# A change to a kernel

A Trainium2 kernel in Tile for eight cores. Each change is traced through the code before it is run; then its result is given, and at the end why.

## The inputs

From the reference program:

~~~python
D_MODEL = 2048
BATCH = 1
SEQ = 512
DEPTH = 1
CHUNK = 64
EPS = 1e-6
POOL_WINDOWS = (2, 4, 8, 16)
POOL_GROUPS = len(POOL_WINDOWS)
POOL_WIDTH = D_MODEL // 4
POOL_GC = POOL_WIDTH // POOL_GROUPS
CONV_WIDTH = D_MODEL // 4
CONV_K = 3
ATTN_HEADS = 8
HEAD_DIM = D_MODEL // 16
ATTN_WIDTH = ATTN_HEADS * HEAD_DIM
IDX_HEADS = 8
IDX_DIM = 64
TOPK_MAX = 256
QBLOCK = 128
N_BRANCH = 3
D_FF = 4 * D_MODEL
COL_SIZES = (
    POOL_WIDTH,
    CONV_WIDTH,
    CONV_WIDTH,
    CONV_WIDTH,
    ATTN_WIDTH,
    ATTN_WIDTH,
    ATTN_WIDTH,
    IDX_HEADS * IDX_DIM,
    IDX_DIM,
    IDX_HEADS,
    N_BRANCH * D_MODEL,
)
IN_WIDTH = sum(COL_SIZES)
kernel_name = "hybrid_pool_conv_dsa_block"
_drawn_inputs = setup_float32
def setup_float32(seed: int = 0) -> dict:
    key = jax.random.key(0)
    ks = jax.random.split(key, 16)
    f32 = jnp.float32
    def nrm(k, shape, fan_in):
        return jax.random.normal(k, shape, f32) * (fan_in ** -0.5)
    return {
        "x": jax.random.normal(ks[0], (BATCH, SEQ, D_MODEL), f32),
        "norm1": 1.0 + 0.02 * jax.random.normal(ks[1], (DEPTH, D_MODEL), f32),
        "w_in": nrm(ks[2], (DEPTH, D_MODEL, IN_WIDTH), D_MODEL),
        "pool_w": nrm(ks[3], (DEPTH, POOL_GROUPS, POOL_GC, POOL_GC), POOL_GC),
        "pool_scale": 1.0 + 0.02 * jax.random.normal(ks[4], (DEPTH, POOL_WIDTH), f32),
        "conv_w": nrm(ks[5], (DEPTH, CONV_K, CONV_WIDTH), CONV_K),
        "q_gain": 1.0 + 0.02 * jax.random.normal(ks[6], (DEPTH, HEAD_DIM), f32),
        "k_gain": 1.0 + 0.02 * jax.random.normal(ks[7], (DEPTH, HEAD_DIM), f32),
        "w_pool_out": nrm(ks[8], (DEPTH, POOL_WIDTH, D_MODEL), POOL_WIDTH),
        "w_conv_out": nrm(ks[9], (DEPTH, CONV_WIDTH, D_MODEL), CONV_WIDTH),
        "w_attn_out": nrm(ks[10], (DEPTH, ATTN_WIDTH, D_MODEL), ATTN_WIDTH),
        "w_o": nrm(ks[11], (DEPTH, D_MODEL, D_MODEL), D_MODEL),
        "norm2": 1.0 + 0.02 * jax.random.normal(ks[12], (DEPTH, D_MODEL), f32),
        "w_ff1": nrm(ks[13], (DEPTH, D_MODEL, D_FF), D_MODEL),
        "w_ff2": nrm(ks[14], (DEPTH, D_FF, D_MODEL), D_FF),
    }
def setup_float32(seed=0):
    import zlib
    import numpy as np
    out = dict(_drawn_inputs(seed))
    spreads = {}
    factors = {'pool_scale': 7.006, 'q_gain': 8.0, 'k_gain': 8.0, 'norm2': 3.559}
    for name, (base, spread) in spreads.items():
        noise = np.random.default_rng([zlib.crc32(name.encode()), seed]).standard_normal(out[name].shape)
        drawn = base * np.exp(spread * noise) if base else spread * noise
        out[name] = __import__('jax').numpy.asarray(drawn.astype(out[name].dtype))
    for name, factor in factors.items():
        out[name] = (out[name] * factor).astype(out[name].dtype)
    return out
def setup_inputs():
    return {k: jnp.asarray(v).astype(jnp.bfloat16) for k, v in setup_float32(0).items()}
~~~

## The kernel

This version passes the check below.

~~~python
from concourse import bass, mybir
A8 = ("core_a", "core_b", "hbm")
BF = mybir.dt.bfloat16
F32 = mybir.dt.float32
ACT = mybir.ActivationFunctionType
OP = mybir.AluOpType
AX = mybir.AxisListType
EPS = 1e-6
NEG = -1.0e30
MARK = -3.0e38
def input_shard_spec():
    return {
        "norm2": (None, A8),
        "conv_w": (None, None, A8),
        "w_pool_out": (None, None, A8),
        "w_conv_out": (None, None, A8),
        "w_attn_out": (None, None, A8),
        "w_o": (None, None, A8),
        "w_ff1": (None, None, A8),
        "w_ff2": (None, None, A8),
    }
class Regions:
    def __init__(self, pool):
        self.pool = pool
        self.top = 0
        self.n = 0
    def region(self, size):
        off = self.top
        self.top += (size + 31) // 32 * 32
        return off
    def tile(self, name, shape, dt, off=None):
        n = mybir.dt.size(dt)
        for s in shape[1:]:
            n *= s
        if off is None:
            off = self.region(n)
        self.n += 1
        return self.pool.tile(shape, dt, name=f"{name}_{self.n}", offset=off)
class Cursor:
    def __init__(self, reg, base, size):
        self.reg, self.base, self.end, self.cur = reg, base, base + size, base
    def tile(self, name, shape, dt):
        n = mybir.dt.size(dt)
        for s in shape[1:]:
            n *= s
        off = self.cur
        self.cur += (n + 31) // 32 * 32
        assert self.cur <= self.end, (name, self.cur, self.end)
        return self.reg.tile(name, shape, dt, off)
def kernel(tc, ins, outs):
    nc = tc.nc
    V, S, G, P, SY = nc.vector, nc.scalar, nc.gpsimd, nc.tensor, nc.sync
    G8 = [list(range(8))]
    x, win, out = ins["x"], ins["w_in"], outs[0]
    import contextlib
    stack = contextlib.ExitStack()
    with stack:
        mem = stack.enter_context(tc.sbuf_pool(name="mem", bufs=1))
        cst = stack.enter_context(tc.sbuf_pool(name="cst", bufs=1))
        psm = stack.enter_context(tc.psum_pool(name="psm", bufs=1))
        drm = stack.enter_context(tc.tile_pool(name="drm", bufs=1, space=bass.MemoryType.DRAM))
        R = Regions(mem)
        r1 = R.region(33280)
        r2 = R.region(32768)
        r3 = R.region(16512)
        r4 = R.region(16384)
        r5 = R.region(24576)
        r6 = R.region(18752)
        r7 = R.region(8192)
        rdb = R.region(8192)
        rc = R.region(8192)
        rgate = R.region(6144)
        rwao = R.region(4096)
        def ps(shape, dt=F32, tag="mm", bufs=4):
            return psm.tile(shape, dt, name=tag, tag=tag, bufs=bufs)
        stack.enter_context(tc.manual_schedule(engines={mybir.EngineType.PE, mybir.EngineType.Pool, mybir.EngineType.DVE, mybir.EngineType.Activation}))
        hist = []
        def load(dst, src, depth=3):
            i = SY.dma_start(out=dst, in_=src)
            if len(hist) >= depth:
                tc.add_manual_dep(
                    i.ins,
                    hist[-depth].ins.name,
                    mybir.DependencyInfo(mybir.DependencyClass.Sync, mybir.DependencyReason.DATA),
                    reason="pace",
                )
            hist.append(i)
            return i
        c6 = Cursor(R, r6, 18752)
        xo = c6.tile("xo", [128, 2048], BF)
        junk = c6.tile("junk", [128, 2048], BF)
        t32 = c6.tile("t32", [128, 16, 64], F32)
        xhl = c6.tile("xhl", [128, 16, 128], BF)
        pidx = c6.tile("pidx", [128, 584], F32)
        gtmp = [r6 + 16384, r6 + 17408]
        pr1 = cst.tile([16, 128], BF, name="pr1")
        S.dma_start(out=pr1[:], in_=ins["norm1"][0].rearrange("(k p) -> k p", p=128))
        prow = cst.tile([11, 128], BF, name="prow")
        xs = R.tile("xs", [128, 4, 2048], BF, r3)
        def load_x(t):
            load(xs[:, t, :], x[0, t * 128 : (t + 1) * 128, :], depth=5)
        wg = R.tile("wg", [128, 16, 768], BF, r5)
        pid_s = SY.partition_id()
        def load_gate(b):
            for q in range(2):
                load(
                    wg[:, 8 * q : 8 * q + 8, b * 256 : (b + 1) * 256],
                    win[0, 1024 * q : 1024 * q + 1024, bass.ds(5704 + b * 2048 + pid_s * 256, 256)].rearrange(
                        "(k p) c -> p k c", p=128
                    ),
                    depth=4,
                )
        load_x(0)
        load_x(1)
        load_gate(0)
        load_x(2)
        load_x(3)
        xown = x[0].rearrange("(t q) d -> t q d", q=128)[:, bass.ds(pid_s * 16, 16), :]
        for half in range(2):
            load(xo[half * 64 : half * 64 + 64, :], xown, depth=4)
        c1 = Cursor(R, r1, 33280)
        widx = c1.tile("widx", [128, 16, 584], BF)
        wqkv = c1.tile("wqkv", [128, 16, 384], BF)
        work = c1.tile("work", [80, 512], F32)
        wu = R.tile("wu", [128, 16, 256], BF, r7)
        c2 = Cursor(R, r2, 24576)
        for k in range(4):
            load(
                widx[:, 4 * k : 4 * k + 4, :],
                win[0, 512 * k : 512 * k + 512, 5120:5704].rearrange("(k p) c -> p k c", p=128),
            )
        load_gate(1)
        pw = c2.tile("pw", [128, 4, 128], BF)
        load(pw[:], ins["pool_w"][0].rearrange("g c d -> c g d"))
        wpo = c2.tile("wpo", [128, 4, 256], BF)
        load(wpo[:], ins["w_pool_out"][0].rearrange("(g p) c -> p g c", p=128))
        for b in range(3):
            for q in range(2):
                load(
                    wqkv[:, 8 * q : 8 * q + 8, b * 128 : (b + 1) * 128],
                    win[0, 1024 * q : 1024 * q + 1024, bass.ds(2048 + b * 1024 + pid_s * 128, 128)].rearrange(
                        "(k p) c -> p k c", p=128
                    ),
                )
        for b, base in enumerate((512, 0, 1024, 1536)):
            load(
                wu[:, :, b * 64 : (b + 1) * 64],
                win[0, :, bass.ds(base + pid_s * 64, 64)].rearrange("(k p) c -> p k c", p=128),
            )
        load_gate(2)
        wco = R.tile("wco", [128, 4, 256], BF)
        for s in range(4):
            load(
                wco[:, s, :],
                ins["w_conv_out"][0].rearrange("(i s p) c -> s i p c", i=8, p=16)[s],
            )
        wao = R.tile("wao", [128, 8, 256], BF, rwao)
        ogo = R.region(8192)
        wo = R.tile("wo", [128, 16, 256], BF, ogo)
        xres = R.tile("xres", [128, 4, 256], BF)
        warm = cst.tile([1, 1], F32, name="warm")
        V.memset(warm[:], 0.0)
        S.activation(warm[:], warm[:], ACT.Tanh)
        zb = R.tile("zb", [128, 128], BF, rgate + 3072)
        V.memset(zb[:], 0.0)
        pz = ps([128, 128])
        def spin(n):
            for _ in range(n):
                P.matmul(pz[:], zb[:], zb[:], start=True, stop=True)
        spin(40)
        id32 = cst.tile([128, 128], F32, name="id32")
        ones32 = cst.tile([128, 128], F32, name="ones32")
        V.memset(ones32[:], 1.0)
        V.memset(prow[:], 0.0)
        G.affine_select(
            out=id32[:], in_=ones32[:], pattern=[[-1, 128]], compare_op=OP.is_equal, fill=0.0, base=0, channel_multiplier=1
        )
        S.dma_start(out=prow[0:2, :], in_=ins["norm2"][0].rearrange("(k p) -> k p", p=128))
        S.dma_start(out=prow[2:6, :], in_=ins["pool_scale"][0].rearrange("(k p) -> k p", p=128))
        S.dma_start(out=prow[6:7, :], in_=ins["q_gain"][:, :])
        S.dma_start(out=prow[7:8, :], in_=ins["k_gain"][:, :])
        S.dma_start(out=prow[8:11, 0:64], in_=ins["conv_w"][0])
        idb = cst.tile([128, 128], BF, name="idb")
        V.tensor_copy(idb[:], id32[:])
        mhalf = cst.tile([128, 1], F32, name="mhalf")
        G.memset(mhalf[:], -0.5)
        s2 = cst.tile([128, 64], F32, name="s2")
        V.tensor_add(s2[:], id32[:, 0:64], id32[:, 64:128])
        mp = cst.tile([128, 16], F32, name="mp")
        V.tensor_reduce(out=mp[:], in_=id32[:].rearrange("k (a p) -> k p a", p=16), axis=AX.X, op=OP.add)
        tsel8 = cst.tile([128, 8], F32, name="tsel8")
        V.tensor_reduce(out=tsel8[:], in_=id32[:].rearrange("k (a p) -> k a p", p=16), axis=AX.X, op=OP.add)
        tsel = cst.tile([128, 4], F32, name="tsel")
        V.tensor_add(tsel[:], tsel8[:, 0:4], tsel8[:, 4:8])
        pid_v = V.partition_id()
        zt = cst.tile([16, 128], F32, name="zt")
        G.memset(zt[:, 0:64], NEG)
        G.memset(zt[:, 64:128], 0.0)
        m0 = cst.tile([128, 128], BF, name="m0")
        G.memset(m0[:], 0.0)
        G.memset(m0[0:64, 64:128], -1.0)
        oneb = cst.tile([128, 1], BF, name="oneb")
        G.memset(oneb[:], 1.0)
        iot = R.tile("iot", [128, 128], F32, rgate)
        diff = R.tile("diff", [128, 256], F32, rgate + 512)
        bnd = R.tile("bnd", [128, 256], F32, rgate + 1536)
        bfs = R.tile("bfs", [128, 128], F32, rgate + 2560)
        G.iota(iot[:], pattern=[[1, 128]], base=1, channel_multiplier=0, allow_small_or_imprecise_dtypes=True)
        G.iota(diff[:], pattern=[[1, 256]], base=0, channel_multiplier=-1, allow_small_or_imprecise_dtypes=True)
        wtab = cst.tile([128, 4, 2], F32, name="wtab")
        for g, w in enumerate((2, 4, 8, 16)):
            G.memset(wtab[:, g, 0:1], float(w))
            G.memset(wtab[:, g, 1:2], 1.0 / w)
        wsel = cst.tile([128, 2], F32, name="wsel")
        bhi = cst.tile([128, 384], BF, name="bhi")
        blo = cst.tile([128, 128], BF, name="blo")
        def make_band():
            V.tensor_copy(wsel[:], wtab[:, bass.ds(pid_v // 2, 1), :].rearrange("p o c -> p (o c)"))
            V.tensor_scalar(bnd[:], diff[:], wsel[:, 0:1], None, OP.is_lt)
            V.scalar_tensor_tensor(bnd[:], diff[:], 0.0, bnd[:], OP.is_ge, OP.mult)
            G.tensor_scalar(bfs[:], iot[:], wsel[:, 0:1], None, OP.min)
            V.scalar_tensor_tensor(bhi[:, 0:128], bnd[:, 0:128], wsel[:, 1:2], id32[:], OP.mult, OP.subtract)
            V.tensor_scalar(bhi[:, 128:256], bnd[:, 128:256], wsel[:, 1:2], None, OP.mult)
            V.reciprocal(bfs[:], bfs[:])
        def make_band_first():
            V.tensor_tensor(bfs[:], bfs[:], bnd[:, 0:128], OP.mult)
            V.tensor_tensor(bfs[:], bfs[:], id32[:], OP.subtract)
            V.tensor_copy(bhi[:, 256:384], bfs[:])
            V.tensor_tensor(blo[:], bfs[:], bhi[:, 256:384], OP.subtract)
        make_band()
        n1t = cst.tile([128, 16], F32, name="n1t")
        tpn = ps([128, 16], BF, tag="tp", bufs=2)
        P.transpose(tpn[:], pr1[:], idb[0:16, 0:16])
        V.tensor_copy(n1t[:], tpn[:])
        n1 = n1t[:]
        ssq = cst.tile([128, 5], F32, name="ssq")
        rst = cst.tile([128, 5], F32, name="rst")
        def rstd(i, src):
            S.activation(junk[:], src, ACT.Square, accum_out=ssq[:, i : i + 1])
            G.tensor_scalar(rst[:, i : i + 1], ssq[:, i : i + 1], 1.0 / 2048, EPS, OP.mult, OP.add)
            G.tensor_tensor(rst[:, i : i + 1], rst[:, i : i + 1], mhalf[:], OP.pow)
        xT = R.tile("xT", [128, 16, 512], BF, r4)
        rbc = R.tile("rbc", [128, 512], F32)
        prb = ps([128, 512], F32, tag="at", bufs=2)
        def x_part(t, kk, act=False):
            tp = ps([128, 8, 128], BF) if act else ps([128, 8, 128], BF, tag="tp", bufs=2)
            for k8 in range(8):
                k = kk * 8 + k8
                P.transpose(tp[:, k8, :], xs[:, t, k * 128 : (k + 1) * 128], idb[:])
            if act:
                for k8 in range(8):
                    k = kk * 8 + k8
                    S.activation(xT[:, k, t * 128 : (t + 1) * 128], tp[:, k8, :], ACT.Copy, scale=n1t[:, k : k + 1])
            else:
                V.tensor_tensor(
                    xT[:, kk * 8 : kk * 8 + 8, t * 128 : (t + 1) * 128],
                    tp[:],
                    n1[:, kk * 8 : kk * 8 + 8].unsqueeze(2).to_broadcast([128, 8, 128]),
                    OP.mult,
                )
        def x_stat(h):
            for t in (2 * h, 2 * h + 1):
                dg = cst.tile([128, 128], F32, name="dg", bufs=2)
                V.tensor_scalar(dg[:], id32[:], rst[:, t : t + 1], None, OP.mult)
                P.matmul(prb[:, t * 128 : (t + 1) * 128], ones32[:], dg[:], start=True, stop=True)
            S.copy(rbc[:, h * 256 : h * 256 + 256], prb[:, h * 256 : h * 256 + 256])
        def gate_mm(i, h, hooks=None):
            pg = ps([128, 256])
            hs = slice(h * 256, h * 256 + 256)
            for k in range(16):
                P.matmul(pg[:], wg[:, k, i * 128 : (i + 1) * 128], xT[:, k, hs], start=(k == 0), stop=(k == 15))
                if hooks and k in hooks:
                    hooks[k]()
            def evac():
                if i < 2:
                    gt = cst.tile([128, 256], F32, name="gte", bufs=2)
                else:
                    gt = R.tile("gt", [128, 256], F32, gtmp[i % 2])
                V.tensor_tensor(gt[:], pg[:], rbc[:, hs], OP.mult)
                S.activation(gates[i][:, hs], gt[:], ACT.Tanh, scale=0.5)
            return evac
        gates = [R.tile("gate", [128, 512], BF) for i in range(2)]
        x_part(0, 0)
        rstd(0, xs[:, 0, :])
        x_part(0, 1, act=True)
        spin(8)
        x_part(1, 0)
        rstd(1, xs[:, 1, :])
        x_part(1, 1)
        spin(20)
        make_band_first()
        g00 = gate_mm(0, 0, {11: lambda: (x_part(2, 0), rstd(2, xs[:, 2, :]), x_part(2, 1))})
        g10 = gate_mm(1, 0, {6: lambda: x_part(3, 1, act=True), 11: lambda: x_part(3, 0)})
        tpo = ps([128, 16, 64], BF, tag="tp", bufs=2)
        for k in range(16):
            P.transpose(tpo[:, k, :], xo[0:64, k * 128 : (k + 1) * 128], idb[0:64, 0:64])
        x_stat(0)
        V.tensor_tensor(t32[:], tpo[:], n1.unsqueeze(2).to_broadcast([128, 16, 64]), OP.mult)
        g00()
        S.activation(xhl[:, :, 0:64], t32[:], ACT.Copy)
        g10()
        rstd(4, xo[:])
        V.tensor_tensor(xhl[:, :, 64:128], t32[:], xhl[:, :, 0:64], OP.subtract)
        g01 = gate_mm(0, 1)
        V.memset(work[:], NEG)
        prm = cst.tile([128, 11], F32, name="prm")
        tpp = ps([128, 11], BF, tag="tp", bufs=2)
        P.transpose(tpp[:], prow[:], idb[0:11, 0:11])
        V.tensor_copy(prm[:], tpp[:])
        qg = cst.tile([128, 1], F32, name="qg")
        V.tensor_scalar(qg[:], prm[:, 6:7], 128.0 ** -0.5, None, OP.mult)
        s2r = cst.tile([128, 64], F32, name="s2r")
        V.tensor_scalar(s2r[:], s2[:], rst[:, 4:5], None, OP.mult)
        rstd(3, xs[:, 3, :])
        g11 = gate_mm(1, 1)
        kir = c2.tile("kir", [64, 8, 64], F32)
        c3 = Cursor(R, r2 + 24576, 8192)
        mkr = [None] + [c3.tile("mkr", [128, 128 * (t + 1)], BF) for t in range(1, 4)]
        mko = c3.tile("mko", [80, 512], BF)
        dr = R.tile("dr", [128, 4, 512], BF, rdb)
        br = R.tile("br", [128, 4, 512], BF, rdb + 4096)
        cr = [R.tile("cr", [128, 8, 256], BF, rc + 4096 * h) for h in range(2)]
        cc = None
        def bcast(sem, dst, src, **kw):
            inc = cc.remote_dma_broadcast_einops(dst, src, remote_sem=cc.sems[sem], **kw)
            cc.wait_inc(cc.sems[sem], inc, acquire=[dst])
        with tc.collective(
            replica_groups=G8,
            shared_outs=[kir[:], dr[:], br[:], cr[0][:], cr[1][:]] + [mkr[t][:] for t in range(1, 4)],
            sems=8,
        ) as cc:
            pq = ps([128, 512])
            pk = ps([128, 72], tag="at", bufs=2)
            pki = ps([64, 64], tag="at", bufs=2)
            def idx_q(k):
                P.matmul(pq[:], xhl[:, k, :], widx[:, k, 0:512], start=(k == 0), stop=(k == 15))
            def idx_k(k):
                P.matmul(pk[:], xhl[:, k, :], widx[:, k, 512:584], start=(k == 0), stop=(k == 15))
            for k in range(8):
                idx_k(k)
            for k in range(6):
                idx_q(k)
            for k in range(8, 12):
                idx_k(k)
            for k in range(6, 8):
                idx_q(k)
            for k in range(12, 16):
                idx_k(k)
            V.tensor_copy(pidx[:, 512:584], pk[:])
            for k in range(8, 11):
                idx_q(k)
            P.matmul(pki[:], pidx[:, 512:576], s2r[:], start=True, stop=True)
            for k in range(11, 16):
                idx_q(k)
            kio = cst.tile([64, 64], F32, name="kio")
            V.tensor_copy(kio[:], pki[:])
            bcast(0, kir[:], kio[:], repeat="R d o -> S d R o")
            wa = c2.tile("wa", [128, 8, 16], F32)
            V.tensor_tensor(
                wa[:],
                pidx[:, 576:584].unsqueeze(2).to_broadcast([128, 8, 16]),
                mp[:].unsqueeze(1).to_broadcast([128, 8, 16]),
                OP.mult,
            )
            x_stat(1)
            V.tensor_copy(pidx[:, 0:256], pq[:, 0:256])
            S.copy(pidx[:, 256:512], pq[:, 256:512])
            g01()
            g11()
            gates.extend(R.tile("gate", [128, 512], BF, rgate + 1024 * i) for i in range(4))
            qiT = c2.tile("qiT", [64, 4, 8, 16], F32)
            wi4 = cst.tile([128, 4], F32, name="wi4")
            def fold_q():
                pqi = ps([64, 8, 64], tag="at", bufs=2)
                for h in range(8):
                    P.matmul(pqi[:, h, :], pidx[:, h * 64 : (h + 1) * 64], s2[:], start=True, stop=True)
                V.tensor_copy(qiT[:].rearrange("d t h p -> d h t p"), pqi[:].rearrange("d h (t p) -> d h t p", p=16))
                pw4 = ps([128, 4], tag="at", bufs=2)
                P.matmul(pw4[:], wa[:].rearrange("k h p -> k (h p)"), tsel[:], start=True, stop=True)
                V.tensor_copy(wi4[:], pw4[:])
            g20 = gate_mm(2, 0, {6: fold_q})
            load(wao[:], ins["w_attn_out"][0].rearrange("(h p) c -> p h c", p=128))
            for q in range(2):
                load(
                    wo[:, 8 * q : 8 * q + 8, :],
                    ins["w_o"][0, 1024 * q : 1024 * q + 1024, :].rearrange("(k p) c -> p k c", p=128),
                )
            load(xres[:], x[0, :, bass.ds(pid_s * 256, 256)].rearrange("(t p) c -> p t c", p=128))
            kiT = c2.tile("kiT", [64, 4, 8, 16], F32)
            V.tensor_copy(kiT[:].rearrange("d t r p -> d r t p"), kir[:].rearrange("d r (t p) -> d r t p", p=16))
            rels = []
            for t in (3, 2, 1):
                n = 128 * (t + 1)
                psc = ps([128, 512])
                P.matmul(
                    psc[:, 0:n],
                    qiT[:, t, :, :].rearrange("d h p -> d (h p)"),
                    kiT[:, 0 : t + 1, :, :].rearrange("d t r p -> d (t r p)"),
                    start=True,
                    stop=True,
                )
                rel = c2.tile("rel", [128, 512], F32)
                V.tensor_scalar(rel[:, 0:n], psc[:, 0:n], 0.0, wi4[:, t : t + 1], OP.max, OP.mult)
                rels.append((t, rel))
            pwT = c2.tile("pwT", [128, 4, 128], BF)
            tpw = ps([128, 4, 128], BF, tag="tp", bufs=2)
            for g in range(4):
                P.transpose(tpw[:, g, :], pw[:, g, :], idb[:])
            for t, rel in rels:
                n = 128 * (t + 1)
                b = 32 * (t - 1)
                pss = ps([16, 512], tag="at", bufs=2)
                P.matmul(pss[:, 0:n], mp[:], rel[:, 0:n], start=True, stop=True)
                S.copy(work[b : b + 16, 0 : n - 64], pss[:, 0 : n - 64])
                V.tensor_tensor(
                    work[b : b + 16, n - 64 : n],
                    pss[:, n - 64 : n],
                    zt[:, bass.ds((pid_v // 4) * 64, 64)],
                    OP.add,
                )
            g20()
            g30 = gate_mm(3, 0)
            for g in range(4):
                S.activation(pwT[:, g, :], tpw[:, g, :], ACT.Copy, scale=prm[:, 2 + g : 3 + g])
            def rounds(n):
                for r in range(n):
                    m8 = cst.tile([80, 8], F32, name="m8", bufs=2)
                    V.max(out=m8[:], in_=work[:])
                    V.match_replace(out=work[:], in_to_replace=m8[:], in_values=work[:], imm_value=MARK)
            rounds(1)
            g30()
            rounds(15)
            V.tensor_scalar(mko[:], work[:], MARK, 1.0, OP.is_equal, OP.subtract)
            qT = R.tile("qT", [128, 512], BF)
            kT = R.tile("kT", [128, 512], BF)
            vv = R.tile("vv", [128, 4, 128], BF)
            uu = R.tile("uu", [128, 4, 64], BF)
            qks = {}
            def qkv_t(t):
                tq = ps([128, 2, 128], F32, tag="tp", bufs=2)
                for i in range(2):
                    P.transpose(tq[:, i, :], qks[t][:, i, :], id32[:])
                S.activation(qT[:, t * 128 : (t + 1) * 128], tq[:, 0, :], ACT.Copy, scale=qg[:])
                S.activation(kT[:, t * 128 : (t + 1) * 128], tq[:, 1, :], ACT.Copy, scale=prm[:, 7:8])
            def qkv(t):
                pp = ps([128, 384])
                for k in range(16):
                    P.matmul(pp[:], xT[:, k, t * 128 : (t + 1) * 128], wqkv[:, k, :], start=(k == 0), stop=(k == 15))
                    if k == 15 and t:
                        qkv_t(t - 1)
                sq2 = cst.tile([128, 2], F32, name="sq2", bufs=2)
                jk = cst.tile([128, 128], BF, name="jk")
                r = rst[:, t : t + 1]
                for i in range(2):
                    S.activation(jk[:], pp[:, i * 128 : (i + 1) * 128], ACT.Square, scale=r, accum_out=sq2[:, i : i + 1])
                S.activation(vv[:, t, :], pp[:, 256:384], ACT.Copy, scale=r)
                G.tensor_scalar(sq2[:], sq2[:], 1.0 / 128, EPS, OP.mult, OP.add)
                G.tensor_tensor(sq2[:], sq2[:], mhalf[:].to_broadcast([128, 2]), OP.pow)
                G.tensor_scalar(sq2[:], sq2[:], r, None, OP.mult)
                qk = cst.tile([128, 2, 128], F32, name="qk", bufs=2)
                for i in range(2):
                    S.activation(qk[:, i, :], pp[:, i * 128 : (i + 1) * 128], ACT.Copy, scale=sq2[:, i : i + 1])
                qks[t] = qk
            w1 = [R.tile("w1", [128, 4, 1024], BF, r2 + 8192 * q) for q in range(4)]
            w2 = [R.tile("w2", [128, 16, 256], BF, r1 + 8192 * q) for q in range(4)]
            def load_w1(q, d):
                for e in range(2):
                    r = 512 * q + 256 * e
                    load(
                        w1[q][:, 2 * e : 2 * e + 2, :], ins["w_ff1"][0, r : r + 256, :].rearrange("(k p) c -> p k c", p=128), depth=d
                    )
            def load_w2(q, d):
                for e in range(2):
                    r = 2048 * q + 1024 * e
                    load(
                        w2[q][:, 8 * e : 8 * e + 8, :], ins["w_ff2"][0, r : r + 1024, :].rearrange("(k p) c -> p k c", p=128), depth=d
                    )
            wfn = R.tile("wfn", [128, 4, 256], BF, r6)
            for gg in range(2):
                pf = ps([128, 2, 256])
                for g2 in range(2):
                    g = gg * 2 + g2
                    P.matmul(pf[:, g2, :], pwT[:, g, :], wpo[:, g, :], start=True, stop=True)
                S.copy(wfn[:, gg * 2 : gg * 2 + 2, :], pf[:])
            load_w2(0, 2)
            load_w2(1, 2)
            wf = R.tile("wf", [128, 4, 256], BF)
            wfd = drm.tile([512, 256], BF, name="wfd")
            SY.dma_start(out=wfd[:].rearrange("(g p) c -> p g c", p=128), in_=wfn[:])
            for s in range(4):
                load(wf[:, s, :], wfd[:].rearrange("(i s p) c -> s i p c", i=8, p=16)[s])
            qkv(0)
            for q in range(3):
                load_w1(q, 2)
            load_w2(2, 1)
            qkv(1)
            qkv(2)
            qkv(3)
            co = R.tile("co", [128, 512], BF)
            rl, rp = [r3 + 8256, r3 + 10304], [r3 + 12352, r3 + 14400]
            att = {}
            def attn_l(t):
                n = 128 * (t + 1)
                pl = ps([128, 512], tag="at", bufs=2)
                P.matmul(pl[:, 0:n], qT[:, t * 128 : (t + 1) * 128], kT[:, 0:n], start=True, stop=True)
                lm = R.tile("lm", [128, 512], F32, rl[t % 2])
                mk = m0 if t == 0 else mkr[t]
                V.scalar_tensor_tensor(lm[:, 0:n], mk[:, 0:n], -NEG, pl[:, 0:n], OP.mult, OP.add)
                st = cst.tile([128, 2], F32, name="st", bufs=2)
                V.tensor_reduce(out=st[:, 0:1], in_=lm[:, 0:n], axis=AX.X, op=OP.max, negate=True)
                pb = R.tile("pb", [128, 512], BF, rp[t % 2])
                S.activation(pb[:, 0:n], lm[:, 0:n], ACT.Exp, bias=st[:, 0:1], accum_out=st[:, 1:2])
                att[t] = pb, st
            def attn_n(t):
                n = 128 * (t + 1)
                pb, st = att[t]
                V.reciprocal(st[:, 1:2], st[:, 1:2])
                V.tensor_scalar(pb[:, 0:n], pb[:, 0:n], st[:, 1:2], 0.5, OP.mult, OP.mult)
            def attn_t(t):
                n = 128 * (t + 1)
                pT = R.tile("pT", [128, 512], BF, rp[t % 2] + 1024)
                tp = ps([128, 512], BF, tag="tp", bufs=2)
                for b in range(t + 1):
                    P.transpose(tp[:, b * 128 : (b + 1) * 128], att[t][0][:, b * 128 : (b + 1) * 128], idb[:])
                V.tensor_copy(pT[:, 0:n], tp[:, 0:n])
                att[t] = pT
            def attn_v(t):
                po = ps([128, 128], tag="at", bufs=2)
                for b in range(t + 1):
                    P.matmul(po[:], vv[:, b, :], att[t][:, b * 128 : (b + 1) * 128], start=(b == 0), stop=(b == t))
                S.copy(co[:, t * 128 : (t + 1) * 128], po[:])
            def send_c(h):
                bcast(6 + h, cr[h][:], co[:, h * 256 : (h + 1) * 256], repeat="R p f -> S p R f")
            bo = R.tile("bo", [64, 512], BF)
            do = R.tile("do", [64, 512], BF)
            cy = Cursor(R, r3, 8256)
            zz = cy.tile("zz", [64, 514], F32)
            cb = cy.tile("cb", [64, 512], F32)
            cx = cy.tile("cx", [64, 512], F32)
            ub = cy.tile("ub", [64, 512], BF)
            cw = prm[0:64, 8:11]
            pu = ps([128, 512])
            for k in range(16):
                P.matmul(pu[:], wu[:, k, 0:128], xT[:, k, :], start=(k == 0), stop=(k == 15))
                if k == 11:
                    qkv_t(3)
            pc = ps([128, 512])
            for k in range(16):
                P.matmul(pc[:], wu[:, k, 128:256], xT[:, k, :], start=(k == 0), stop=(k == 15))
            for t in range(1, 4):
                b = 32 * (t - 1)
                bcast(t, mkr[t][:], mko[b : b + 16, 0 : 128 * (t + 1)], repeat="R p c -> S (R p) c")
            V.tensor_tensor(ub[:], pu[64:128, :], rbc[64:128, :], OP.mult)
            V.memset(zz[:, 0:2], 0.0)
            attn_l(0)
            g40 = gate_mm(4, 0)
            V.tensor_tensor(zz[:, 2:514], pc[0:64, :], rbc[0:64, :], OP.mult)
            attn_n(0)
            tpu = ps([128, 4, 64], BF, tag="tp", bufs=2)
            for t in range(4):
                P.transpose(tpu[:, t, :], ub[:, t * 128 : (t + 1) * 128], idb[0:64, 0:64])
            S.copy(uu[:], tpu[:])
            V.tensor_tensor(cx[:], pc[64:128, :], rbc[64:128, :], OP.mult)
            attn_l(1)
            V.tensor_tensor(zz[:, 2:514], zz[:, 2:514], cx[:], OP.mult)
            attn_t(0)
            pd = ps([64, 512], tag="at", bufs=2)
            for t in range(4):
                terms = [(uu[:, t, :], bhi[:, 256:384] if t == 0 else bhi[:, 0:128])]
                terms.append((uu[:, t, :], blo[:]) if t == 0 else (uu[:, t - 1, :], bhi[:, 128:256]))
                for i, (l, m) in enumerate(terms):
                    P.matmul(pd[:, t * 128 : (t + 1) * 128], l, m, start=(i == 0), stop=(i == 1))
            S.activation(do[:], pd[:], ACT.Copy, scale=0.5)
            bcast(5, dr[:], do[:], repeat="R (s p) c -> S (R p) s c", sizes={"s": 4, "p": 16})
            S.activation(cx[:], zz[:, 0:512], ACT.Copy, scale=cw[:, 0:1])
            g50 = gate_mm(5, 0)
            attn_n(1)
            g40()
            V.tensor_tensor(cb[:], pu[0:64, :], rbc[0:64, :], OP.mult)
            V.scalar_tensor_tensor(cx[:], zz[:, 1:513], cw[:, 1:2], cx[:], OP.mult, OP.add)
            attn_v(0)
            attn_l(2)
            attn_t(1)
            V.scalar_tensor_tensor(cx[:], zz[:, 2:514], cw[:, 2:3], cx[:], OP.mult, OP.add)
            V.scalar_tensor_tensor(bo[:], cx[:], 0.5, cb[:], OP.mult, OP.mult)
            bcast(4, br[:], bo[:], repeat="R (s p) c -> S (R p) s c", sizes={"s": 4, "p": 16})
            cm = Cursor(R, r7, 8192)
            abt = [cm.tile("ab", [128, 256], F32) for _ in range(4)]
            tmt = [cm.tile("tm", [128, 256], F32) for _ in range(2)]
            msg = [cm.tile("mmsg", [128, 2, 256], BF) for _ in range(2)]
            def merge_ab(h, j):
                hs = slice(h * 256, h * 256 + 256)
                pa = ps([128, 256])
                pb_ = ps([128, 256])
                for s in range(4):
                    P.matmul(pa[:], wf[:, s, j * 128 : (j + 1) * 128], dr[:, s, hs], start=(s == 0), stop=(s == 3))
                for s in range(4):
                    P.matmul(pb_[:], wco[:, s, j * 128 : (j + 1) * 128], br[:, s, hs], start=(s == 0), stop=(s == 3))
                ab, tm = abt[h * 2 + j], tmt[j]
                V.scalar_tensor_tensor(ab[:], gates[j][:, hs], 1.0, pa[:], OP.add, OP.mult)
                V.scalar_tensor_tensor(tm[:], gates[2 + j][:, hs], 1.0, pb_[:], OP.add, OP.mult)
                V.tensor_tensor(ab[:], ab[:], tm[:], OP.add)
            def merge_c(h, j):
                hs = slice(h * 256, h * 256 + 256)
                pcc = ps([128, 256])
                for e in range(8):
                    P.matmul(pcc[:], wao[:, e, j * 128 : (j + 1) * 128], cr[h][:, e, :], start=(e == 0), stop=(e == 7))
                tm = tmt[j]
                V.scalar_tensor_tensor(tm[:], gates[4 + j][:, hs], 1.0, pcc[:], OP.add, OP.mult)
                V.tensor_tensor(msg[h][:, j, :], tm[:], abt[h * 2 + j][:], OP.add)
            g21 = gate_mm(2, 1)
            g50()
            attn_n(2)
            attn_v(1)
            send_c(0)
            attn_l(3)
            attn_t(2)
            g31 = gate_mm(3, 1)
            g21()
            attn_n(3)
            attn_v(2)
            attn_t(3)
            g41 = gate_mm(4, 1)
            g31()
            attn_v(3)
            send_c(1)
            merge_ab(0, 0)
            g51 = gate_mm(5, 1)
            g41()
            merge_ab(0, 1)
            g51()
        load_w1(3, 1)
        load_w2(3, 1)
        c7 = Cursor(R, r4, 16384)
        mr = [R.tile("mr", [128, 8, 2, 256], BF, r6 + 8192 * h) for h in range(2)]
        x1r = [R.tile("x1r", [128, 8, 516], BF, r3 + 8256 * h) for h in range(2)]
        x1b = c7.tile("x1b", [128, 2, 512], BF)
        x1t = c7.tile("x1t", [128, 4, 256], BF)
        r2t = cst.tile([128, 4], F32, name="r2t")
        xmsg = [c7.tile("xmsg", [128, 516], BF) for _ in range(2)]
        def w_o(h, hook=None):
            sq = c7.tile("sq", [128, 2, 256], BF)
            for j in range(2):
                px = ps([128, 256])
                for k in range(16):
                    P.matmul(
                        px[:],
                        wo[:, k, j * 128 : (j + 1) * 128],
                        mr[h][:, k // 2, k % 2, :],
                        start=(k == 0),
                        stop=(k == 15),
                        skip_group_check=True,
                    )
                    if hook and j == 0 and k == 5:
                        hook()
                    if k == 0:
                        for b in range(2):
                            P.matmul(
                                px[:, b * 128 : (b + 1) * 128],
                                xres[:, 2 * h + b, j * 128 : (j + 1) * 128],
                                idb[:],
                                start=False,
                                stop=False,
                                skip_group_check=True,
                            )
                S.activation(sq[:, j, :], px[:], ACT.Square)
                V.tensor_scalar(xmsg[h][:, j * 256 : (j + 1) * 256], px[:], prm[:, j : 1 + j], None, OP.mult)
                S.copy(x1b[:, j, h * 256 : (h + 1) * 256], px[:])
            return sq
        def w_o_send(h, sq):
            pq2 = ps([128, 2], tag="at", bufs=2)
            for b in range(2):
                for j in range(2):
                    P.matmul(pq2[:, b : b + 1], sq[:, j, b * 128 : (b + 1) * 128], oneb[:], start=(j == 0), stop=(j == 1))
            V.tensor_copy(xmsg[h][:, 512:514], pq2[:])
            V.tensor_tensor(xmsg[h][:, 514:516], pq2[:], xmsg[h][:, 512:514], OP.subtract)
            bcast(2 + h, x1r[h][:], xmsg[h][:], repeat="R p f -> S p R f")
        def x1_rows(h):
            tp = ps([128, 2, 256], BF, tag="tp", bufs=2)
            for b in range(2):
                for j in range(2):
                    t = 2 * h + b
                    P.transpose(tp[:, b, j * 128 : (j + 1) * 128], x1b[:, j, t * 128 : (t + 1) * 128], idb[:])
            S.copy(x1t[:, 2 * h : 2 * h + 2, :], tp[:])
        with tc.collective(
            replica_groups=G8, shared_outs=[mr[0][:], mr[1][:], x1r[0][:], x1r[1][:]], sems=4, stream="mid"
        ) as cc:
            merge_c(0, 0)
            merge_c(0, 1)
            bcast(0, mr[0][:], msg[0][:], repeat="R p j f -> S p R j f")
            merge_ab(1, 0)
            merge_ab(1, 1)
            merge_c(1, 0)
            merge_c(1, 1)
            bcast(1, mr[1][:], msg[1][:], repeat="R p j f -> S p R j f")
            sq = w_o(0)
            sq = w_o(1, lambda: w_o_send(0, sq))
            x1_rows(0)
            w_o_send(1, sq)
        fr = [
            [R.tile("fr", [128, 8, 512], BF, o) for o in offs]
            for offs in ((r5, r5 + 8192, r5 + 16384, rdb), (r6, r6 + 8192, rc, r7))
        ]
        og = [R.tile("og", [128, 8, 256], BF, (ogo, ogo + 4096, rgate, rgate + 4096)[t]) for t in range(4)]
        fm = [c7.tile("fm", [128, 2, 256], BF) for _ in range(4)]
        rr = [c7.tile("rr", [128, 256], BF) for _ in range(2)]
        def ff1(h):
            V.tensor_reduce(
                out=r2t[:, 2 * h : 2 * h + 2],
                in_=x1r[h][:, :, 512:516].rearrange("p r (l b) -> p b r l", b=2),
                axis=AX.XY,
                op=OP.add,
            )
            V.tensor_scalar(r2t[:, 2 * h : 2 * h + 2], r2t[:, 2 * h : 2 * h + 2], 1.0 / 2048, EPS, OP.mult, OP.add)
            V.reciprocal(r2t[:, 2 * h : 2 * h + 2], r2t[:, 2 * h : 2 * h + 2])
            for ft in range(8):
                py = ps([128, 256])
                for k in range(16):
                    P.matmul(
                        py[:],
                        w1[k // 4][:, k % 4, ft * 128 : (ft + 1) * 128],
                        x1r[h][:, k // 2, (k % 2) * 256 : (k % 2) * 256 + 256],
                        start=(k == 0),
                        stop=(k == 15),
                    )
                S.activation(rr[ft % 2][:], py[:], ACT.Relu)
                f = fm[ft // 2 % 4]
                V.scalar_tensor_tensor(f[:, ft % 2, :], py[:], 0.0, rr[ft % 2][:], OP.max, OP.mult)
                if ft % 2 == 1:
                    bcast(ft // 2, fr[h][ft // 2][:], f[:].rearrange("p a f -> p (a f)"), repeat="R p f -> S p R f")
                if h == 0 and ft == 0:
                    x1_rows(1)
        obs = [c7.tile("ob", [128, 256], BF) for _ in range(2)]
        def ff2(t):
            h = t // 2
            po = ps([128, 256])
            n = 0
            for pc_ in range(4):
                for e in range(8):
                    for a in range(2):
                        kc = e * 8 + pc_ * 2 + a
                        P.matmul(
                            po[:],
                            fr[h][pc_][:, e, a * 256 + (t % 2) * 128 : a * 256 + (t % 2) * 128 + 128],
                            w2[kc // 16][:, kc % 16, :],
                            start=(n == 0),
                            stop=(n == 63),
                        )
                        n += 1
            ob = obs[t % 2]
            V.scalar_tensor_tensor(ob[:], po[:], r2t[:, t : t + 1], x1t[:, t, :], OP.mult, OP.add)
            n = 64 if t == 3 else 128
            for i in range(0, 128, n):
                bcast(4 + t + i // 64, og[t][i : i + n], ob[i : i + n, :], repeat="R p c -> S p R c")
                SY.dma_start(
                    out=out[0, t * 128 + i : t * 128 + i + n, :], in_=og[t][i : i + n].rearrange("p r c -> p (r c)")
                )
        with tc.collective(replica_groups=G8, shared_outs=[f[:] for f in fr[0]], sems=4, stream="ffa") as cc:
            ff1(0)
        with tc.collective(
            replica_groups=G8, shared_outs=[f[:] for f in fr[1]] + [o[:] for o in og], sems=9, stream="ffb"
        ) as cc:
            ff1(1)
            for t in range(4):
                ff2(t)
~~~

## The check

Each version is built for the chip and then run in the instruction-level simulator with its race detector on. The run must end, and the outputs must be finite and agree with the reference within bounds. A version can fail by a data race, a semaphore race, a deadlock, NaN or inf, wrong values, a read of memory that it has not written, or a refusal by the build. The simulator fills memory that was never written with NaN and refuses most reads of bytes that still belong to an earlier tile. Tile gives a tile its slot at its first write; tiles of one tag take their slots in the order in which the code first writes them, while other ready work may be reordered; a deadlock over slots is found when the kernel is built. The race detector takes semaphore waits and drains, with what follows from them, as order. Queue order serves between TensorE's matmuls and transposes, except in the row-tile case below; on another engine it does not order a compute instruction's write after an earlier compute instruction's read, whatever the distance. It also counts as data races, when nothing orders them, two engines on one PSUM bank and 32-partition quadrant, reads included; two matmuls from different row tiles of one tiling mode into one bank and quadrant; and two Pool instructions in which different Q7 cores both read or both write the same 16 partitions, the cores being counted from each operand's start partition. A wait on an engine's compute instruction covers its earlier compute instructions. Most reads of SBUF or PSUM bytes last written under another tensor's name are refused, padding included.

## Change 1, to the kernel above

~~~diff
--- before.py
+++ after.py
@@ -93,6 +93,7 @@
         xhl = c6.tile("xhl", [128, 16, 128], BF)
         pidx = c6.tile("pidx", [128, 584], F32)
         gtmp = [r6 + 16384, r6 + 17408]
+        gto = r6 + 8192
         pr1 = cst.tile([16, 128], BF, name="pr1")
         S.dma_start(out=pr1[:], in_=ins["norm1"][0].rearrange("(k p) -> k p", p=128))
         prow = cst.tile([11, 128], BF, name="prow")
@@ -482,16 +483,16 @@
                     g = gg * 2 + g2
                     P.matmul(pf[:, g2, :], pwT[:, g, :], wpo[:, g, :], start=True, stop=True)
                 S.copy(wfn[:, gg * 2 : gg * 2 + 2, :], pf[:])
-            load_w2(0, 2)
-            load_w2(1, 2)
+            for q in range(3):
+                load_w1(q, 2)
             wf = R.tile("wf", [128, 4, 256], BF)
             wfd = drm.tile([512, 256], BF, name="wfd")
             SY.dma_start(out=wfd[:].rearrange("(g p) c -> p g c", p=128), in_=wfn[:])
             for s in range(4):
                 load(wf[:, s, :], wfd[:].rearrange("(i s p) c -> s i p c", i=8, p=16)[s])
             qkv(0)
-            for q in range(3):
-                load_w1(q, 2)
+            load_w2(0, 2)
+            load_w2(1, 2)
             load_w2(2, 1)
             qkv(1)
             qkv(2)
@@ -547,43 +548,6 @@
             pc = ps([128, 512])
             for k in range(16):
                 P.matmul(pc[:], wu[:, k, 128:256], xT[:, k, :], start=(k == 0), stop=(k == 15))
-            for t in range(1, 4):
-                b = 32 * (t - 1)
-                bcast(t, mkr[t][:], mko[b : b + 16, 0 : 128 * (t + 1)], repeat="R p c -> S (R p) c")
-            V.tensor_tensor(ub[:], pu[64:128, :], rbc[64:128, :], OP.mult)
-            V.memset(zz[:, 0:2], 0.0)
-            attn_l(0)
-            g40 = gate_mm(4, 0)
-            V.tensor_tensor(zz[:, 2:514], pc[0:64, :], rbc[0:64, :], OP.mult)
-            attn_n(0)
-            tpu = ps([128, 4, 64], BF, tag="tp", bufs=2)
-            for t in range(4):
-                P.transpose(tpu[:, t, :], ub[:, t * 128 : (t + 1) * 128], idb[0:64, 0:64])
-            S.copy(uu[:], tpu[:])
-            V.tensor_tensor(cx[:], pc[64:128, :], rbc[64:128, :], OP.mult)
-            attn_l(1)
-            V.tensor_tensor(zz[:, 2:514], zz[:, 2:514], cx[:], OP.mult)
-            attn_t(0)
-            pd = ps([64, 512], tag="at", bufs=2)
-            for t in range(4):
-                terms = [(uu[:, t, :], bhi[:, 256:384] if t == 0 else bhi[:, 0:128])]
-                terms.append((uu[:, t, :], blo[:]) if t == 0 else (uu[:, t - 1, :], bhi[:, 128:256]))
-                for i, (l, m) in enumerate(terms):
-                    P.matmul(pd[:, t * 128 : (t + 1) * 128], l, m, start=(i == 0), stop=(i == 1))
-            S.activation(do[:], pd[:], ACT.Copy, scale=0.5)
-            bcast(5, dr[:], do[:], repeat="R (s p) c -> S (R p) s c", sizes={"s": 4, "p": 16})
-            S.activation(cx[:], zz[:, 0:512], ACT.Copy, scale=cw[:, 0:1])
-            g50 = gate_mm(5, 0)
-            attn_n(1)
-            g40()
-            V.tensor_tensor(cb[:], pu[0:64, :], rbc[0:64, :], OP.mult)
-            V.scalar_tensor_tensor(cx[:], zz[:, 1:513], cw[:, 1:2], cx[:], OP.mult, OP.add)
-            attn_v(0)
-            attn_l(2)
-            attn_t(1)
-            V.scalar_tensor_tensor(cx[:], zz[:, 2:514], cw[:, 2:3], cx[:], OP.mult, OP.add)
-            V.scalar_tensor_tensor(bo[:], cx[:], 0.5, cb[:], OP.mult, OP.mult)
-            bcast(4, br[:], bo[:], repeat="R (s p) c -> S (R p) s c", sizes={"s": 4, "p": 16})
             cm = Cursor(R, r7, 8192)
             abt = [cm.tile("ab", [128, 256], F32) for _ in range(4)]
             tmt = [cm.tile("tm", [128, 256], F32) for _ in range(2)]
@@ -608,6 +572,48 @@
                 tm = tmt[j]
                 V.scalar_tensor_tensor(tm[:], gates[4 + j][:, hs], 1.0, pcc[:], OP.add, OP.mult)
                 V.tensor_tensor(msg[h][:, j, :], tm[:], abt[h * 2 + j][:], OP.add)
+            S.copy(ub[:], pu[64:128, :])
+            for t in range(1, 4):
+                b = 32 * (t - 1)
+                bcast(t, mkr[t][:], mko[b : b + 16, 0 : 128 * (t + 1)], repeat="R p c -> S (R p) c")
+            G.memset(zz[:, 0:2], 0.0)
+            G.tensor_tensor(zz[:, 2:514], pc[0:64, :], rbc[0:64, :], OP.mult)
+            G.tensor_tensor(cx[:], pc[64:128, :], rbc[64:128, :], OP.mult)
+            G.tensor_tensor(zz[:, 2:514], zz[:, 2:514], cx[:], OP.mult)
+            attn_l(0)
+            tpu = ps([128, 4, 64], BF, tag="tp", bufs=2)
+            for t in range(4):
+                P.transpose(tpu[:, t, :], ub[:, t * 128 : (t + 1) * 128], idb[0:64, 0:64])
+            for t in range(4):
+                S.activation(uu[:, t, :], tpu[:, t, :], ACT.Copy, scale=rst[:, t : t + 1])
+            attn_n(0)
+            g40 = gate_mm(4, 0)
+            attn_l(1)
+            attn_t(0)
+            pd = ps([64, 512], tag="at", bufs=2)
+            for t in range(4):
+                terms = [(uu[:, t, :], bhi[:, 256:384] if t == 0 else bhi[:, 0:128])]
+                terms.append((uu[:, t, :], blo[:]) if t == 0 else (uu[:, t - 1, :], bhi[:, 128:256]))
+                for i, (l, m) in enumerate(terms):
+                    P.matmul(pd[:, t * 128 : (t + 1) * 128], l, m, start=(i == 0), stop=(i == 1))
+            S.activation(do[:], pd[:], ACT.Copy, scale=0.5)
+            bcast(5, dr[:], do[:], repeat="R (s p) c -> S (R p) s c", sizes={"s": 4, "p": 16})
+            S.activation(cx[:], zz[:, 0:512], ACT.Copy, scale=cw[:, 0:1])
+            t1 = R.tile("t1", [64, 512], F32, gto)
+            G.tensor_tensor(cb[:], pu[0:64, :], rbc[0:64, :], OP.mult)
+            G.tensor_scalar(t1[:], zz[:, 1:513], cw[:, 1:2], None, OP.mult)
+            G.tensor_tensor(cx[:], cx[:], t1[:], OP.add)
+            G.tensor_scalar(t1[:], zz[:, 2:514], cw[:, 2:3], 0.5, OP.mult, OP.mult)
+            S.activation(cx[:], cx[:], ACT.Copy, scale=0.5)
+            G.tensor_tensor(cx[:], cx[:], t1[:], OP.add)
+            G.tensor_tensor(bo[:], cx[:], cb[:], OP.mult)
+            bcast(4, br[:], bo[:], repeat="R (s p) c -> S (R p) s c", sizes={"s": 4, "p": 16})
+            g50 = gate_mm(5, 0)
+            attn_n(1)
+            g40()
+            attn_v(0)
+            attn_l(2)
+            attn_t(1)
             g21 = gate_mm(2, 1)
             g50()
             attn_n(2)
@@ -625,10 +631,8 @@
             attn_v(3)
             send_c(1)
             merge_ab(0, 0)
-            g51 = gate_mm(5, 1)
             g41()
             merge_ab(0, 1)
-            g51()
         load_w1(3, 1)
         load_w2(3, 1)
         c7 = Cursor(R, r4, 16384)
@@ -688,7 +692,9 @@
             merge_c(0, 0)
             merge_c(0, 1)
             bcast(0, mr[0][:], msg[0][:], repeat="R p j f -> S p R j f")
+            g51 = gate_mm(5, 1)
             merge_ab(1, 0)
+            g51()
             merge_ab(1, 1)
             merge_c(1, 0)
             merge_c(1, 1)
~~~

### Trace

1. Hunks, in order.
- `gto = r6 + 8192`: an offset in region r6, no memory access.
- Loads: `load_w1` for q 0..2 moves before the `wfd` round trip and `load_w2(0)`, `load_w2(1)` move after `qkv(0)`. This touches r2, r1 and the pacing list `hist`.
- The block of mask broadcasts, pooling, convolution and `attn_*(0..2)` calls is removed from before `cm`.
- It returns after `merge_c`, rewritten. `ub` comes from `S.copy`, `uu` takes its scale from `rst`, and the convolution products run on `G`. A new tile `t1` [64,512] F32 sits at r6+8192. Semaphores 1, 2, 3, 5 and 4 are still used.
- `g51 = gate_mm(5, 1)` and `g51()` leave the first collective and enter the "mid" one around `merge_ab(1, 0)`. This touches tag "mm", `gates[5]`, `gtmp[1]`, `wg` and `xT`.

2. Region r6. `c6` places xo at 0..4096, junk at 4096..8192, t32 at 8192..12288, xhl at 12288..16384 and pidx from 16384. `t1` needs 512 × 4 = 2048 bytes, so it covers r6+8192..r6+10240, inside t32. Is t32 still live? Its last reader is `V.tensor_tensor(xhl[:, :, 64:128], t32[:], xhl[:, :, 0:64], OP.subtract)`, long before. The next owner is `mr[1]` at r6+8192..r6+16384, in the "mid" collective, after `bo` has been formed from `t1`. `wfn` covers only r6..r6+2048. The first access to `t1` is a full write, `G.tensor_scalar(t1[:], zz[:, 1:513], ...)`. No stale read arises here.

3. Load order. `w1[0..2]` occupies r2..r2+24576, the whole of `c2`. Could the earlier `load_w1` wait on something issued later? The c2 tiles include pw, wpo, kir, wa, qiT, kiT, rel and pwT. Their last readers are the `pf` matmuls on `pwT` and `wpo`, the transposes of `pw` and the earlier index work, all written above the new place of the loads. `mkr` and `mko` start at r2+24576 and belong to `w1[3]`, which is not moved.
`w2[0]` and `w2[1]` cover r1..r1+16384, inside widx (16 × 584 × 2 = 18688 bytes), already consumed. `w2[2]` covers 16384..24576 and overlaps wqkv (18688..30976), so it must wait for `qkv(3)`. That load stays after `qkv(0)`, and `qkv` needs nothing loaded behind it. The `wf` loads precede it. The pacing edges point backwards only, through `hist[-depth]`. No cycle appears.

4. Tag "mm", four slots. From `pu` the order is pu, pc, pg40, pg50, pg21, pg31, pg41, then pa and pb_ of `merge_ab(0, 0)`, then pa and pb_ of `merge_ab(0, 1)`.
- pu's slot is taken again by a later tile. Its readers are `S.copy(ub[:], pu[64:128, :])` and `cb`, both written before `g21 = gate_mm(2, 1)`.
- pc's slot is taken again too, and pc is read only by the two products above.
- pg41 takes pg40's slot, and `g40()` comes earlier.
- pa takes pg50's slot and pb_ takes pg21's, with `g50()` and `g21()` earlier.
- The second pair takes pg31's slot and that of the first pa, with `g31()` and `merge_ab(0, 0)` earlier.

Tag order alone gives no deadlock.

5. The new `ub` and `uu`. Does leaving out `rbc` change the value? Before, channel rows were multiplied by the token's rstd in the free dimension and then transposed. Now the raw product is transposed and `S.activation(uu[:, t, :], tpu[:, t, :], ACT.Copy, scale=rst[:, t : t + 1])` scales by token on the partition axis. Column t of `rst` holds that tile's rstd, because `rstd(t, xs[:, t, :])` ran for t = 0..3. The mathematics agrees, apart from where the bf16 rounding falls. ScalarE may read PSUM and write SBUF, so both lines are legal.

6. The convolution products. The lines are:
`G.tensor_tensor(zz[:, 2:514], pc[0:64, :], rbc[0:64, :], OP.mult)`
`G.tensor_tensor(cx[:], pc[64:128, :], rbc[64:128, :], OP.mult)`
`G.tensor_tensor(cb[:], pu[0:64, :], rbc[0:64, :], OP.mult)`
What memory are `pc` and `pu` in? `pc = ps([128, 512])` and `pu = ps([128, 512])`, and `ps` returns `psm.tile(...)` with `psm = tc.psum_pool(name="psm", bufs=1)`. Both are PSUM tiles written by `P.matmul`. `G` is `nc.gpsimd`.
So three Pool instructions take a PSUM input. The Trainium skill's PSUM page says GpSimd has no PSUM port in either direction, and that a GpSimd instruction with a PSUM operand fails the back end's BIR verifier. The engine is named explicitly, not chosen through `nc.any`, so no routing can move these operations elsewhere. The removed lines performed the same products on `V`, which may read PSUM. This is an illegal operand at build time.

7. Could the printed code already contain a legal form of this access? The other `G` instructions are `affine_select` on ones32, `iota`, `memset` on SBUF tiles, `tensor_scalar` on `bfs`, `rst` and `sq2`, and `tensor_tensor` on `rst` and `sq2`. Every one has only SBUF operands from `cst` or `R`. Nothing printed lets Pool read PSUM, so the suspicion of step 6 stands.

8. The remaining Pool operations: `t1` from `zz` and `cw`, the adds into `cx`, and `bo`. All are in SBUF on partitions 0..63. `cw = prm[0:64, 8:11]` is an SBUF fp32 pointer scalar. Is the algebra kept? `cx` becomes 0.5 × (tap0 + tap1), then adds 0.5 × tap2 from `t1`, and is multiplied by `cb`. That equals the old 0.5 × (sum) × cb. The first two columns of `zz` come from `G.memset(zz[:, 0:2], 0.0)`. Values would be right if the instructions were allowed.

9. The move of `g51`. `gates[5]` columns 256..511 are first read in `merge_c(1, 1)`, after `g51()`. `xT` lies in r4, which `c7` reuses; the first c7 writes come in `w_o`, after the gate matmuls on PE. `gtmp[1]` is r6+17408..18432, above the end of `mr[1]` at r6+16384. `wg` in r5 is given to `fr` only later. In "mid" the "mm" order is the two pcc tiles, pg51, then pa and pb_ of `merge_ab(1, 0)`. `g51()` follows, and the next pa and pb_ reuse the slots of the second pcc and of the pa of `merge_ab(1, 0)`, both read by then. This closes.

10. Broadcasts. The mask, pooling and convolution broadcasts keep semaphores 1, 2, 3, 5 and 4, each used once in the first collective, and each `bcast` still pairs its increment with its wait. `merge_ab(0, 0)` still follows both the `dr` and `br` broadcasts. No semaphore fault appears.

11. Weighing. Layout, slots, load order, algebra and semaphores all close. The three `G.tensor_tensor` lines reading `pc` and `pu` do not: they place a PSUM operand on an engine that cannot reach PSUM. This does not depend on any schedule and is met before a simulation could start. The forecast is a refusal by the build on the first of them, the write of `zz[:, 2:514]` from `pc[0:64, :]`.

Verdict before the run: the build refuses it (chance of passing: 2 in 100).

### Result

The version was refused by the build.

~~~text
ValueError: I-973 (InstTensorTensor): ins[0], tensor 'mm_940', is in PSUM, which the Pool engine (nc.gpsimd) cannot read or write, and the compiler refuses it. Issue this instruction on nc.vector or nc.scalar, or give it a tensor in SBUF
~~~

## Trying a fix

Step 6 found this fault. In I-973, ins[0] is pc[0:64, :], named mm_940, a PSUM input on nc.gpsimd. The cx product from pc and the cb product from pu repeat the slip. All three move to nc.vector; the SBUF work stays on Pool.

~~~diff
--- before.py
+++ after.py
@@ -578,6 +578,6 @@
                 bcast(t, mkr[t][:], mko[b : b + 16, 0 : 128 * (t + 1)], repeat="R p c -> S (R p) c")
             G.memset(zz[:, 0:2], 0.0)
-            G.tensor_tensor(zz[:, 2:514], pc[0:64, :], rbc[0:64, :], OP.mult)
-            G.tensor_tensor(cx[:], pc[64:128, :], rbc[64:128, :], OP.mult)
+            V.tensor_tensor(zz[:, 2:514], pc[0:64, :], rbc[0:64, :], OP.mult)
+            V.tensor_tensor(cx[:], pc[64:128, :], rbc[64:128, :], OP.mult)
             G.tensor_tensor(zz[:, 2:514], zz[:, 2:514], cx[:], OP.mult)
             attn_l(0)
@@ -601,5 +601,5 @@
             S.activation(cx[:], zz[:, 0:512], ACT.Copy, scale=cw[:, 0:1])
             t1 = R.tile("t1", [64, 512], F32, gto)
-            G.tensor_tensor(cb[:], pu[0:64, :], rbc[0:64, :], OP.mult)
+            V.tensor_tensor(cb[:], pu[0:64, :], rbc[0:64, :], OP.mult)
             G.tensor_scalar(t1[:], zz[:, 1:513], cw[:, 1:2], None, OP.mult)
             G.tensor_tensor(cx[:], cx[:], t1[:], OP.add)
~~~

Each product now has one PSUM and one SBUF input on an engine that may read both, and the removed code used the same three forms. The remaining Pool operands are SBUF tiles starting at partition 0. The four "mm" slots still close, since pu and pc are read before g21 and g31. The risk is a hidden fault in the moved loads or in the g51 placement across the collective boundary, which the refusal kept from being run. Chance of passing: 85 in 100.

The patched version passed the check.

The pass confirms that moving the three PSUM reads from Pool to `nc.vector` cures the fault; the patched version was not run on a chip. It gives up the offload of these products, while the products on SBUF stay on Pool. The try says "ins[0] is pc[0:64, :]" as fact; that is only likely, since `pu` is also a tile of tag "mm". The load order and the moved `g51` passed only together.

## Why change 1 failed

The rule is stated by the message and by the Trainium skill's PSUM page: the Pool engine can neither read nor write PSUM. In the kernel before the change the three products that the change moved to Pool stood on `V`, which may read PSUM, and its Pool instructions had only SBUF operands.

On a chip. The build refuses this version, so no program exists and nothing reaches a chip.

The trace in hindsight. The forecast was right. Step 6 decided it: it traced `pc` and `pu` to `psm` and set them against the explicit engine `G`. Step 7, which holds, found the Pool operands of the kernel before the change in SBUF.

Step 8's list of the remaining Pool operations is incomplete: it leaves out `G.tensor_tensor(zz[:, 2:514], zz[:, 2:514], cx[:], OP.mult)`, whose operands are all in SBUF, so its conclusion stands. Recounted: `t1` takes 512 × 4 = 2048 bytes, inside t32's 4096; widx takes 18688; wqkv ends at 30976.

Naming the `zz` write as the first refused line is likely, not shown, because the message ties its tensor to no line. The failing run settles nothing about load order, slots or the moved `g51`. The patched version keeps those changes and passes, so the check has no objection to them taken together.

To carry over. When elementwise work is moved from VectorE to `nc.gpsimd`, trace each operand, the output included, back to the pool that allocates it. An elementwise instruction that reads or writes a tile from a PSUM pool must stay on VectorE or ScalarE. To use a PSUM value on Pool, one of those two must first copy it to SBUF.
